# A change to a kernel

A Trainium2 kernel in raw Bass. Each change is traced through the code before it is run; then its result is given, and at the end why.

## The inputs

From the reference program:

~~~python
D_MODEL = 1024
BATCH = 1
SEQ = 1024
DEPTH = 2
GRID_W = 64
CTX_LEN = 256
F32 = jnp.float32
ALPHA = (2.0 * DEPTH) ** 0.25
BETA = (8.0 * DEPTH) ** -0.25
LN_EPS = 1e-5
NORM_EPS = 1e-6
NEG = -1e30
GLA_HEADS = 4
GLA_DK = 64
GLA_DV = 128
GLA_RANK = 16
GLA_TAU = 16.0
GLA_CHUNK = 64
NA_HEADS = 8
NA_DH = 64
NA_KH = 8
NA_KW = 16
ML_HEADS = 4
ML_DQK = 64
ML_DV = 128
ML_CHUNK = 64
SW_HEADS = 8
SW_KV_HEADS = 2
SW_DH = 64
SW_WINDOW = 128
SW_BLOCK = 128
ROPE_BASE = 10000.0
GLA_W = GLA_HEADS * GLA_DV
NA_W = NA_HEADS * NA_DH
ML_W = ML_HEADS * ML_DV
SW_W = SW_HEADS * SW_DH
EVEN_SPLITS = (GLA_HEADS * GLA_DK, GLA_HEADS * GLA_DK, GLA_W, GLA_W, 2 * GLA_RANK, NA_W, NA_W, NA_W, NA_W)
ODD_SPLITS = (ML_HEADS * ML_DQK, ML_HEADS * ML_DQK, ML_W, ML_W, 4 * ML_HEADS, SW_W, SW_KV_HEADS * SW_DH, SW_KV_HEADS * SW_DH, SW_W)
EVEN_IN = sum(EVEN_SPLITS)
ODD_IN = sum(ODD_SPLITS)
EVEN_OUT = GLA_W + NA_W
ODD_OUT = ML_W + SW_W
N_EVEN = (DEPTH + 1) // 2
N_ODD = DEPTH // 2
def setup_inputs(seed: int = 0) -> dict:
    key = jax.random.key(seed)
    ks = jax.random.split(key, 20)
    def nrm(k, shape, scale):
        return jax.random.normal(k, shape, F32) * scale
    ml_base = jnp.stack([jnp.full((ML_HEADS,), -1.0, F32), jnp.linspace(3.0, 6.0, ML_HEADS, dtype=F32)])
    return {
        'x': nrm(ks[0], (BATCH, SEQ, D_MODEL), 1.0),
        'c': nrm(ks[1], (BATCH, D_MODEL), 1.0),
        'ctx': nrm(ks[2], (BATCH, CTX_LEN, D_MODEL), 1.0),
        'c_ctx': nrm(ks[3], (D_MODEL,), 1.0),
        'w_ada': nrm(ks[4], (DEPTH, D_MODEL, 3 * D_MODEL), 0.5 * D_MODEL ** -0.5),
        'b_ada': nrm(ks[5], (DEPTH, 3 * D_MODEL), 0.02),
        'ln_g': 1.0 + nrm(ks[6], (DEPTH, D_MODEL), 0.02),
        'ln_b': nrm(ks[7], (DEPTH, D_MODEL), 0.02),
        'w_in_even': nrm(ks[8], (N_EVEN, D_MODEL, EVEN_IN), D_MODEL ** -0.5),
        'w_out_even': nrm(ks[9], (N_EVEN, EVEN_OUT, D_MODEL), BETA * EVEN_OUT ** -0.5),
        'gla_gate_w': nrm(ks[10], (N_EVEN, 2, GLA_RANK, GLA_HEADS * GLA_DK), GLA_RANK ** -0.5),
        'gla_gate_b': 2.0 + nrm(ks[11], (N_EVEN, 2, GLA_HEADS * GLA_DK), 0.1),
        'gla_norm_g': 1.0 + nrm(ks[12], (N_EVEN, GLA_W), 0.02),
        'na_rpb': nrm(ks[13], (N_EVEN, NA_HEADS, 2 * NA_KH - 1, 2 * NA_KW - 1), 0.1),
        'w_in_odd': nrm(ks[14], (N_ODD, D_MODEL, ODD_IN), D_MODEL ** -0.5),
        'w_out_odd': nrm(ks[15], (N_ODD, ODD_OUT, D_MODEL), BETA * ODD_OUT ** -0.5),
        'ml_gate_b': ml_base[None, None] + nrm(ks[16], (N_ODD, 2, 2, ML_HEADS), 0.1),
        'ml_norm_g': 1.0 + nrm(ks[17], (N_ODD, ML_W), 0.02),
        'sw_sink': nrm(ks[18], (N_ODD, SW_HEADS), 0.5),
    }
def setup_inputs(seed=0):
    import zlib
    import numpy as np
    out = dict(_drawn_inputs(seed))
    spreads = {}
    factors = {'ctx': 3.936,
     'c_ctx': 3.433,
     'b_ada': 6.716,
     'gla_gate_w': 4.282,
     'gla_gate_b': 8.0,
     'gla_norm_g': 38.57,
     'na_rpb': 64.0,
     'ml_norm_g': 60.042,
     'sw_sink': 64.0}
    for name, (base, spread) in spreads.items():
        noise = np.random.default_rng([zlib.crc32(name.encode()), seed]).standard_normal(out[name].shape)
        drawn = base * np.exp(spread * noise) if base else spread * noise
        out[name] = jnp.asarray(drawn.astype(out[name].dtype))
    for name, factor in factors.items():
        out[name] = (out[name] * factor).astype(out[name].dtype)
    return out
~~~

## The kernel

This version passes the check below. Parts that the changes do not touch are left out, as marked.

~~~python
from collections import namedtuple
from contextlib import ExitStack
import numpy as np
import concourse.bass as bass
from concourse import mybir
ALU = mybir.AluOpType
ACT = mybir.ActivationFunctionType
AX_X = mybir.AxisListType.X
F32 = mybir.dt.float32
P = 128
D = 1024
KT = D // P
LAT = 1024
CTX = 256
T = CTX + LAT
NT = T // P
# ... lines 17 to 22 left out
CHUNK = 64
GRID_W = 64
ROWS = LAT // GRID_W
DH = 64
QSCALE = DH ** -0.5
# ... lines 28 to 44 left out
VG = 8 * 3 + CT
GATE_ROWS = 64
WBUFS = 5
CHUNKS_ALL = [(0, CTX), (CTX, 512), (CTX + 512, 512)]
CHUNKS_LAT = CHUNKS_ALL[1:]
# ... lines 50 to 55 left out
CONST_W = _off
# ... lines 57 to 104 left out
    out, done, other = [], 0, 0
# ... lines 106 to 130 left out
    slots, passed, done, out = sum(s[0] != "softmax" for s in main), 0, 0, []
# ... lines 132 to 138 left out
def project(kind, dest, chunks):
    out = []
    for t0, n in chunks:
        bank, stage = Slot(), Slot()
        out += [("mm", kind, dest, t0, n, bank, stage, part) for part in range(4)]
        if dest in ("rq", "kk") and t0 >= CTX:
            out.append(("rope", kind, dest, t0, n, Slot(), stage))
    if dest == "v":
        out += [("vgather", kind[1], g, Slot()) for g in range(-(-VG // 4))]
    return out
# ... lines 149 to 151 left out
def values(group, j):
    return project((group, j, "v0"), "vt", [(t0, 2 * P) for t0 in range(0, T, 2 * P)])
# ... lines 154 to 161 left out
        turns = [("ptrans", *named(x), g) for g in range(len(turn_groups(named(x)[1])))] if 0 <= x < n else []
# ... lines 163 to 171 left out
    out, at = [], 0
    for j in range(4):
        last = j == 3
        to = len(steps) if last else (j + 1) * per
        weave = interleave if l else alternate
        out += weave([s for step in steps[at:to] for s in step], fills[j])
        at = to
# ... lines 179 to 212 left out
def ada(l, tiles):
    out = []
    for x in range(0, len(tiles), 4):
        fs = tuple(tiles[x:x + 4])
# ... lines 217 to 225 left out
def norm(l, ci):
# ... lines 227 to 230 left out
    for f in range(KT + 1):
        if f < KT:
            out.append(("scale", l, ci, f))
        if f and l == 0:
            out.append(("next", ci, f - 1))
    return out
def qkv(group, j, chunks_q=CHUNKS_ALL):
    out = []
    for w in ("q", "k", "v") if group == "na" else ("q", "k"):
        out += project((group, j, w), w, chunks_q if w == "q" else CHUNKS_ALL)
    return out if group == "na" else out + values(group, j)
def between(products, extra):
    ends = [i + 1 for i, s in enumerate(products)
            if s[0] != "mm" and (i + 1 == len(products) or products[i + 1][0] == "mm")
            or s[0] == "mm" and s[7] == 3 and (i + 1 == len(products) or products[i + 1][0] == "mm")]
    out, at, used = [], 0, 0
    for n, e in enumerate(ends):
        out += products[at:e]
        at = e
        while used < (n + 1) * len(extra) // len(ends):
            out.append(extra[used])
# ... lines 252 to 264 stand in the diff
    fills = [between(qkv("na", j + 1), ada(1, range(8 * j, 8 * j + 8))) for j in range(3)] + [sum(gates[9:18], [])]
    s += attention(0, fills, [sum(gates[3 * j:3 * j + 3], []) for j in range(3)])
    s += sum(gates[18:], [])
    s += out_projection(0, 0, CHUNKS_ALL[:2])
    rest = out_projection(0, 1, CHUNKS_ALL[2:])
    s += rest[:7] + [("column_sum", 0, 0), ("column_sum", 0, 1)] + interleave(norm(0, 0) + norm(0, 1), rest[7:])
    ready, rest = [], []
    for kind, dest, chunks in ((("gates",), "gates", CHUNKS_ALL), (("ml", 0, "q"), "q", CHUNKS_LAT),
                               (("ml", 0, "k"), "k", CHUNKS_ALL)):
        ready += project(kind, dest, chunks[:-1])
        rest += project(kind, dest, chunks[-1:])
        if dest == "gates":
            rest.append(("rows",))
    s += ready[:8] + [("column_sum", 0, 2)] + interleave(norm(0, 2), ready[8:]) + rest
    s += values("ml", 0)
    s += [("rows_exp",)]
    s += [("rows_turn", t, Slot()) for t in range(NT)]
    fill = project(("ml", 1, "q"), "q", CHUNKS_LAT) + project(("ml", 1, "k"), "k", CHUNKS_ALL)
    fill += values("ml", 1)
# ... lines 284 to 295 left out
    for st in s:
# ... lines 297 to 304 left out
        at = {"mm": 5, "rope": 5, "ada": 3, "ada_turn": 3, "lin_turn": 2, "rows_turn": 2, "vgather": 3}.get(st[0])
        if at is not None and st[at] is not None:
            fresh = st[at] not in banks
            st[at] = banks.setdefault(st[at], len(banks))
            if fresh:
                u = st[at]
                b = 0 if single is not None else 1 - max(newest, key=lambda k: BANK_TURN[k]) if newest else 0
                BANK_OF[u], FORMER[u] = b, newest.get(b)
                newest[b], BANK_TURN[b] = u, u
        if st[0] in ("mm", "rope"):
            staged = st[2] == "gate" or (st[2] in ("rq", "kk") and st[3] >= CTX)
            st[6] = stages.setdefault(st[6], len(stages)) if staged else None
        out.append(tuple(st))
# ... lines 318 to 327 stand in the diff
RESID = [s for s in SCHEDULE if s[0] == "mm" and s[2] == "out" and s[7] == 0]
RESID_AT = {(s[1][1], s[1][2], s[3]): i for i, s in enumerate(RESID)}
STAGED = {s[6]: s for s in SCHEDULE if s[0] == "mm" and s[7] == 0 and s[6] is not None}
def pair_slot(kind):
    order = [("gla", 0), ("gla", 1), ("na", 0), ("na", 1), ("na", 2), ("na", 3), ("ml", 0), ("ml", 1),
             ("sw", 0), ("sw", 1), ("sw", 2), ("sw", 3)]
    n = order.index(kind[:2])
    return n % 2, (order[n - 2] if n >= 2 else None)
def readers(pair):
    if pair[0] in ("gla", "ml"):
        return [("lin_pe", pair[0] == "ml", pair[1]), ("lin_dve", pair[0] == "ml", pair[1])]
    return [("att_pe", int(pair[0] == "sw"), pair[1])]
def before(uid, n=1):
# ... lines 341 to 343 left out
def turn_banks():
    out, newest = {}, {}
    for s in SCHEDULE:
        if s[0] == "ptrans":
# ... lines 348 to 351 left out
def turned_by(uid, hh):
    return max(g for g, group in enumerate(turn_groups(unit_of(uid))) for item in group if item and item[0] == hh)
class Counts:
    def __init__(self, known, sems):
        self.known, self.sems, self.now, self.new = known, sems, {}, {}
    def up(self, name, *keys, by=1):
        self.now[name] = self.now.get(name, 0) + by
        for key in keys:
            assert key not in self.new, key
            self.new[key] = (name, self.now[name])
        return self.sems[name], by
    def at(self, key):
        name, value = self.known[key] if self.known is not None else ("vector_done", 1)
# ... lines 365 to 371 stand in the diff
    with ExitStack() as stack:
        def sb(name, shape):
            return stack.enter_context(nc.sbuf_tensor(name, shape, F32))
        def bank(name, n=1):
            return stack.enter_context(nc.psum_tensor(name, [P, n * 512], F32))
        sems = {n: stack.enter_context(nc.semaphore(n)) for n in SEMS}
        c = Counts(known, sems)
        at, up = c.at, c.up
        hT = sb("hT", [P, KT, T])
        yT = sb("yT", [P, KT, T])
        weights = sb("weights", [P, WBUFS, KT, P])
        pair = sb("pair", [P, 2, 2 * T + VG * P])
        kvT = sb("kvT", [P, T])
        kvV = sb("kvV", [P, NT, P])
        consts = sb("consts", [P, CONST_W])
        tables = sb("tables", [P, max(TABLES_W, 2 * BIAS)])
        cols = sb("cols", [P, COLS_W])
        mods = sb("mods", [P, 2, 24, 2])
        vstage = sb("vstage", [P, 2, 512])
        work = sb("work", [P, 4100 + 2 * T + P + 512])
        gate_w = sb("gate_w", [P, 512])
# ... lines 393 to 397 left out
        SC = bank("scores", 2)
# ... lines 399 to 401 left out
        TP = [turned[:, 0:512], turned[:, 512:1024]]
        OV = mixed[:, 0:512]
        MI = mixed[:, 512:1024]
        PJ = [bank("proj0"), mixed[:, 1024:1536]]
# ... lines 406 to 412 left out
        def pq(slot):
            return pair[:, slot, 0:T]
        def pk(slot):
# ... lines 416 to 475 left out
        def lin(at, n=2):
# ... lines 477 to 507 left out
        state = [work[:, 26 * P + d * VW:26 * P + (d + 1) * VW] for d in range(2)]
        osum = [work[:, 26 * P + 2 * VW:26 * P + 2 * VW + 512], work[:, 6788:7300]]
        x_stage = [work[:, 0:512], work[:, 512:1024]]
        sq_stage = [work[:, 1024:1536], work[:, 1536:2048]]
        mean_neg, rstd = work[:, 2048:2560], work[:, 2560:3072]
        def two(ap):
            return ap.rearrange("p (h n) -> p h n", h=2)
        def y_tiles(q):
            lo, hi = q["t"]
            y = yT[:, 2 * q["p"]:2 * q["p"] + 2, :].rearrange("p h (t n) -> p h t n", n=P)
            return y[:, :, lo:hi + 1:hi - lo, :]
        def chunk_no(t0):
            return [x[0] for x in CHUNKS_ALL].index(t0)
        def sum_bank(t0):
            return [SC[:, 0:512], SC[:, 512:1024], TP[0][:, :]][chunk_no(t0)]
# ... lines 523 to 533 stand in the diff
            return order[n - 1] if n else None
        def total(t0, n):
            return kvV[:, :, :].rearrange("p t n -> p (t n)")[:, t0:t0 + n]
        def tail(l, ci):
            return (l, ci) == (1, 2)
        def square_bank(ci):
            return [MI, OV, TP[1]][ci]
        def step_before(q, first=0, by=1):
            n = q["p"] * (NT - first) + q["i"] - first - by
            return None if n < 0 else (q["l"], n // (NT - first), n % (NT - first) + first)
        def first_wanted(l):
            return CT if l else 0
        block = stack.enter_context(nc.Block())
        @block.sync
        def _(sp):
            for name, dst, src in (("cols", cols[:, :], a["cols"]), ("ident", consts[:, 0:P], a["consts"][:, 0:P])):
                sp.dma_start(dst, src).then_inc(*up(f"{name}_loaded", ("loaded", name), by=16))
            sent = [0, 0]
            def load_weights(upto):
                while sent[0] < min(upto, len(PLAN)):
                    n = sent[0]
                    if n >= WBUFS:
                        sp.wait_ge(*at(("weight_used", n - WBUFS)))
                    sp.dma_start(weights[:, n % WBUFS, :, :], a["weights"][n]).then_inc(
                        *up(f"weight_loaded{n % WBUFS}", ("weight", n), by=16))
                    sent[0] += 1
            def load_bias(j, hh):
                if j >= 1:
                    sp.wait_ge(*at(("softmax_dve", ("att", 0, j - 1, 7))))
                sp.dma_start(tables[:, hh * BIAS:(hh + 1) * BIAS], a["bias"][2 * j + hh]).then_inc(
                    *up(f"bias_loaded{hh}", ("bias", j, hh), by=16))
# ... lines 565 to 584 stand in the diff
                        if i >= 2:
                            sp.wait_ge(*at(("resid_used", i - 2)))
                        if f == 0 and t0 == (CTX if l else 0):
                            sp.wait_ge(*at(("att_pe", l, 3)))
                            sp.wait_ge(*at(("y_turned", l, 7)))
                            if l:
                                for ci in range(1, 3):
                                    sp.wait_ge(*at(("spill", ci)))
                        src = a["x1T"] if l else a["xT"]
                        sp.dma_start(x_stage[i % 2][:, 0:n], src[f, :, t0:t0 + n]).then_inc(
                            *up(f"residual_loaded{i % 2}", ("resid", i), by=16))
                        sent[1] += 1
                    if s[2] != "lr":
                        load_weights(WEIGHT_AT[s[1]] + WBUFS)
# ... lines 599 to 602 left out
                if s[0] == "centre" and s[1:] == (0, 0, 0):
                    sp.wait_ge(*at(("softmax_dve", ("att", 0, 3, 7))))
                    sp.dma_start(tables[:, 0:TABLES_W], a["tables"]).then_inc(*up("tables_loaded", ("tables",), by=16))
            for ci in range(3):
                sp.wait_ge(*at(("spill", ci)))
            sp.wait_ge(*at(("stored", 1)))
            sp.wait_ge(*at(("stored", 2)))
        @block.tensor
        def _(pe):
            def done(ins, *keys):
                ins.then_inc(*up("tensor_done", *keys))
# ... lines 614 to 636 stand in the diff
                pe.wait_ge(*at(("total", l, KT - 1, t0)))
                done(nc.tensor.matmul(sum_bank(t0)[:, 0:n], const("ones"), total(t0, n), start=True, stop=True,
                                      skip_group_check=True), ("sum", l, t0))
            def s_mm(kind, dest, t0, n, u, stage, part):
                w = WEIGHT_AT.get(kind)
                src = yT if dest == "out" else hT
                if part == 0:
                    pe.wait_ge(*at(("lr_loaded",) if dest == "lr" else ("weight", w)))
                    wait_bank(pe, u)
                    if dest == "vt":
                        pe.wait_ge(*at(("weight", w + 1)))
                    if dest == "gates":
                        pe.wait_ge(*at(("h1", chunk_no(t0))))
                    if dest == "out" and kind[2] == 0:
                        for f in range(KT):
                            early = early_gate(kind[1], f)
                            pe.wait_ge(*at(("y_turned", kind[1], f) if early else ("gated", kind[1], f, t0)))
                if dest in ("vt", "vv"):
                    runs = [(x, k) for x in range(n // P) for k in range(KT)]
                    lo, hi = sorted((w % WBUFS, (w + 1) % WBUFS))
                    for x, k in runs[part * len(runs) // 4:(part + 1) * len(runs) // 4]:
                        tokens = hT[:, k, t0 + x * P:t0 + (x + 1) * P]
                        if dest == "vt":
                            last = nc.tensor.matmul(PJ[BANK_OF[u]][:, 2 * x * P:2 * (x + 1) * P], tokens,
                                                    weights[:, lo:hi + 1:hi - lo, k, :], start=(k == 0), stop=(k == KT - 1))
                        else:
                            last = nc.tensor.matmul(PJ[BANK_OF[u]][:, x * P:(x + 1) * P], tokens,
                                                    weights[:, w % WBUFS, k, :], start=(k == 0), stop=(k == KT - 1))
                    if part == 3:
                        used = [w, w + 1] if dest == "vt" else [w]
                        done(last, ("proj", u), *[("weight_used", x) for x in used if LAST_CHUNK[kind] == t0])
# ... lines 668 to 675 stand in the diff
                        continue
                    last = nc.tensor.matmul(PJ[BANK_OF[u]][:, 0:n], weights[:, w % WBUFS, k, :], src[:, k, t0:t0 + n],
                                            start=(k == 0), stop=(k == KT - 1))
                if part == 3:
                    done(last, ("proj", u), *([("weight_used", "lr" if dest == "lr" else w)] if LAST_CHUNK[kind] == t0 else []))
            def s_centre(l, ci, f):
                if not tail(l, ci):
                    return
                t0, n = CHUNKS_ALL[ci]
                pe.wait_ge(*at(("square", l, ci, f)))
                done(nc.tensor.matmul(square_bank(ci)[:, 0:n], const("ones"), total(t0, n) if f == 0 else
                                      sq_stage[f % 2][:, 0:n], start=(f == 0), stop=(f == KT - 1),
                                      skip_group_check=True),
                     ("square_used", l, ci, f), *([("square_sum", l, ci)] if f == KT - 1 else []))
            def s_square_sum(l, ci):
                if tail(l, ci):
                    return
                t0, n = CHUNKS_ALL[ci]
                pe.wait_ge(*at(("square_used", l, ci, KT - 1)))
                done(nc.tensor.matmul(square_bank(ci)[:, 0:n], const("ones"), total(t0, n), start=True, stop=True,
                                      skip_group_check=True), ("square_sum", l, ci))
# ... lines 697 to 701 left out
            def s_vgather(j, g, u):
# ... lines 703 to 705 left out
                for x in range(4 * g, min(4 * g + 4, VG)):
                    tokens = value_tokens(x)
                    w = tokens.free_size()
                    last = nc.tensor.transpose(PJ[BANK_OF[u]][0:w, x % 4 * P:(x % 4 + 1) * P], tokens, ident)
                done(last, ("proj", u), *([("v_gathered", j)] if 4 * g + 4 >= VG else []))
            def s_scores(uid, unit):
                _, l, j, i = uid
                if i == 0:
                    for w in (("rq",) if l else ("q", "k", "v")):
                        pe.wait_ge(*at(("filled", "sw" if l else "na", j, w)))
                    if l:
                        pe.wait_ge(*at(("filled", "sw", 0, "kk")))
                        pe.wait_ge(*at(("filled", "sw", 0, "vv")))
# ... lines 719 to 727 left out
                for part in ("ctx", "lat") if unit.ctx_first else ("lat", "ctx"):
                    if part == "lat" and not unit.nk:
                        continue
                    for hh in range(2):
                        rows = slice(hh * DH, (hh + 1) * DH)
                        q = unit_queries(pq(att_slot(l, j))[rows, :], unit)
                        keys = kvT[rows, :] if l else pk(att_slot(l, j))[rows, :]
                        to = score_bank[hh]
                        if part == "lat":
                            last = nc.tensor.matmul(to[:, lat_lo:lat_lo + unit.nk], q, unit_keys(keys, unit),
                                                    start=True, stop=True)
                        else:
                            last = nc.tensor.matmul(to[:, ctx_lo:ctx_lo + CTX], q, keys[:, 0:CTX],
                                                    start=True, stop=True)
                done(last, ("scores", uid))
            def s_ptrans(uid, unit, g):
# ... lines 744 to 747 left out
                for x, item in enumerate(group):
                    to = TP[g % 2][:, x * P:(x + 1) * P]
                    if item is None:
                        pe.wait_ge(*at(("sums_wide", uid)))
                        last = nc.tensor.transpose(to, sums_wide[uid[3] % 2], ident)
# ... lines 753 to 755 left out
                    last = nc.tensor.transpose(to[0:w, :], prob[uid[3] % 2][hh][:, o:o + w], ident)
                done(last, ("turned", uid, g))
            def s_pv(uid, unit):
# ... lines 759 to 764 left out
                nch = len(unit.chunks)
                for x, (o, w, place) in enumerate(unit.chunks):
                    for hh in range(2):
                        rows, at_col = slice(hh * DH, (hh + 1) * DH), (hh * nch + x) * P
                        last = nc.tensor.matmul(OV[rows, 0:P], vals[0:w, place, rows],
                                                prob_t[i % 2][0:w, at_col:at_col + P], start=(x == 0),
                                                stop=(x == nch - 1))
                done(last, ("pv", uid), *([("att_pe", l, j)] if i == N_UNITS[l] - 1 else []))
            def s_gate0(t):
# ... lines 774 to 779 stand in the diff
                                      start=True, stop=True), ("gate", t))
            def s_lin_scale(q):
                l, p, i = q["l"], q["p"], q["i"]
                if i == 0:
                    for w in ("q", "k", "v0"):
                        pe.wait_ge(*at(("filled", "ml" if l else "gla", p, w)))
                    if l:
                        pe.wait_ge(*at(("rows_turned", NT - 1)))
                        pe.wait_ge(*at(("tables",)))
                    else:
                        pe.wait_ge(*at(("g", NT - 1)))
# ... lines 791 to 821 left out
                for x in range(2):
                    last = turn_keys(x, OV[:, x * P:(x + 1) * P])
                done(last, ("scale", l, p, i))
            def s_lin_attend(q):
# ... lines 826 to 829 left out
                for x, t in enumerate(q["t"]):
                    for half in range(2):
                        a, b = x * P + half * CHUNK, t * P + half * CHUNK
                        for h in range(2):
                            r = slice(h * DH, (h + 1) * DH)
                            if l:
                                keys, queries = (ap(lin_slot(l, p))[r, b:b + CHUNK] for ap in (pk, pq))
                            else:
                                keys, queries = (ap[r, a:a + CHUNK] for ap in (kin, buf(q, "qin")))
                            last = nc.tensor.matmul((OV, MI)[h][half * CHUNK:(half + 1) * CHUNK,
                                                                    256 + x * CHUNK:256 + (x + 1) * CHUNK],
                                                    keys, queries, start=True, stop=True)
                done(last, ("attend", l, p, i))
            def s_lin_inside(q):
# ... lines 844 to 848 left out
                for h in range(2):
                    for x, t in enumerate(q["t"]):
                        o = (2 * h + x) * CHUNK
                        for half in range(2):
                            r = slice(half * CHUNK, (half + 1) * CHUNK)
                            last = nc.tensor.matmul(out_of(l, h, x)[r, :], buf(q, "at")[r, o:o + CHUNK],
# ... lines 855 to 857 left out
            def s_lin_chunk(q, n):
# ... lines 859 to 867 left out
                if q["wanted"]:
# ... lines 869 to 872 left out
                    for x, d in enumerate(q["d"]):
                        half = n if d == 0 else 1 - n
                        o = x * P + half * CHUNK
                        for h in range(2):
                            r = slice(h * DH, (h + 1) * DH)
                            last = nc.tensor.matmul(out_of(l, h, x)[half * CHUNK:(half + 1) * CHUNK, :],
# ... lines 879 to 883 left out
                for x, (d, t) in enumerate(zip(q["d"], q["t"])):
                    half = n if d == 0 else 1 - n
                    r = slice(half * CHUNK, (half + 1) * CHUNK)
                    for h in range(2):
                        o = x * P + h * DH
                        last = nc.tensor.matmul(TP[half][h * DH:(h + 1) * DH, P:P + vw], buf(q, "kd")[r, o:o + DH],
                                                pv(slot)[r, t, h, 0:vw], start=True, stop=True)
                done(last, ("update", l, p, i, n))
            def s_lin_turn(q, u):
# ... lines 893 to 895 left out
                for x in range(4):
                    xs = slice(x * P, (x + 1) * P)
                    last = nc.tensor.transpose(PJ[BANK_OF[u]][:, xs], osum[i % 2][:, xs], ident)
                done(last, ("proj", u), ("osum_used", l, p, i))
            def s_rows_turn(t, u):
                if t == 0:
                    pe.wait_ge(*at(("rows_act",)))
                    pe.wait_ge(*at(("rows_dve",)))
                wait_bank(pe, u)
                for i, k in enumerate((0, 6, 7)):
                    last = nc.tensor.transpose(PJ[BANK_OF[u]][:, i * GATE_ROWS:(i + 1) * GATE_ROWS],
# ... lines 907 to 913 stand in the diff
                    "lin_inside": s_lin_inside, "lin_chunk": s_lin_chunk, "lin_turn": s_lin_turn, "rows_turn": s_rows_turn,
                    "column_sum": s_column_sum, "centre": s_centre, "square_sum": s_square_sum}
            for s in SCHEDULE:
                if s[0] in part:
                    part[s[0]](*s[1:])
        @block.vector
        def _(dve):
            V = nc.vector
            def link(ins, *keys):
                ins.then_inc(*up("vector_done", *keys))
                dve.wait_ge(*c.last("vector_done"))
            def s_setup():
# ... lines 926 to 935 left out
            def s_ada(l, fs, u):
                dve.wait_ge(*at(("ada", l, fs[0])))
                if ada_before(l, fs):
                    dve.wait_ge(*at(("ada_turn", *ada_before(l, fs))))
                link(V.tensor_copy(ada_rows, ada_bank(fs, u)), ("rows_copied", l, fs[0]),
                     *([("proj_free", u)] if u is not None else []))
            def s_ada_turn(l, fs, u):
                dve.wait_ge(*at(("ada_turn", l, fs[0])))
# ... lines 944 to 956 left out
            def s_mm(kind, dest, t0, n, u, stage, part):
# ... lines 958 to 960 left out
                if dest == "vv":
                    dve.wait_ge(*at(("proj", u)))
                    dve.wait_ge(*at(("sum", 0, CTX + 512)))
# ... lines 964 to 1105 left out
                link(V.tensor_tensor(two(buf(q, "at")), of_two(2), other, ALU.mult),
                     ("attend_done", l, p, i))
# ... lines 1108 to 1159 left out
            def s_rows():
# ... lines 1161 to 1177 left out
                first, then = slice(CTX - 1, None, -1), slice(T - 1, CTX - 1, -1)
# ... lines 1179 to 1218 left out
            def s_next(ci, f):
# ... lines 1220 to 1222 left out
                link(V.tensor_scalar(hT[:, f, t0:t0 + n], yT[:, f, t0:t0 + n], mods[:, 1, 8 + f, w:w + 1],
                                     mods[:, 1, f, w:w + 1], ALU.mult, ALU.add),
                     *([("h1", ci)] if f == KT - 1 else []))
            part = {"setup": s_setup, "ada": s_ada, "ada_turn": s_ada_turn,
                    "modulate": s_modulate, "mm": s_mm,
                    "rope": s_rope, "vgather": s_vgather, "softmax": s_softmax, "ptrans": s_ptrans, "pv": s_pv,
                    "gate0": s_gate0, "lin_scale": s_lin_scale, "lin_mul": s_lin_mul,
                    "lin_attend": s_lin_attend, "lin_chunk": s_lin_chunk, "lin_out": s_lin_out, "lin_norm": s_lin_norm, "rows": s_rows,
                    "centre": s_centre, "square_sum": s_square_sum, "scale": s_scale, "next": s_next}
            for s in SCHEDULE:
                if s[0] in part:
                    part[s[0]](*s[1:])
        @block.scalar
        def _(act):
            def link(ins, *keys):
                ins.then_inc(*up("scalar_done", *keys))
                act.wait_ge(*c.last("scalar_done"))
            def run(out, in_, func, keys=(), **kw):
                link(nc.scalar.activation(out, in_, func, **kw), *keys)
            def s_setup():
# ... lines 1243 to 1248 stand in the diff
                ps = PJ[BANK_OF[u]][:, 0:n]
                if dest == "out":
                    i = RESID_AT[(kind[1], kind[2], t0)]
                    act.wait_ge(*at(("resid", i)))
                    run(x_stage[i % 2][:, 0:n], x_stage[i % 2][:, 0:n], ACT.Copy, [("resid_scaled", i)], scale=ALPHA)
                    return
                if dest == "vv" or dest == "vt" and kind[0] == "gla":
                    return
                act.wait_ge(*at(("proj", u)))
                if dest == "vt":
# ... lines 1259 to 1261 left out
                    run(value_tiles(kind, t0), two_tiles(u), ACT.Copy,
                        [("proj_free", u)] + ([("filled", *kind)] if t0 + n == T else []))
                    return
                if stage is not None:
                    if stage >= 2:
                        act.wait_ge(*at(("stage_used", stage - 2)))
                    else:
                        act.wait_ge(*at(("weight_used", "lr")))
# ... lines 1270 to 1274 left out
                    else:
                        run(st, ps, ACT.Copy, [("staged", stage), ("proj_free", u)],
                            scale=QSCALE if dest == "rq" else 1.0)
# ... lines 1278 to 1281 left out
                elif dest == "gates":
                    act.wait_ge(*at(("spill", chunk_no(t0))))
# ... lines 1284 to 1288 left out
                elif dest == "v":
# ... lines 1290 to 1295 left out
                    for c, (c0, nc_) in enumerate(KEY_COLS):
                        last = c == 3
# ... lines 1298 to 1303 left out
                else:
# ... lines 1305 to 1307 left out
                    dst = (pq if dest == "q" else pk)(slot)[:, t0:t0 + n]
                    if kind[0] == "na" and dest == "q" and t0 >= CTX:
                        dst, ps = by_box(pq(slot), t0, n, True), by_box(ps, 0, n, False)
                    scaled = dest == ("k" if kind[0] == "ml" else "q")
                    run(dst, ps, ACT.Copy, [("proj_free", u)] + ([("filled", *kind)] if t0 + n == T else []),
                        scale=QSCALE if scaled else 1.0)
# ... lines 1314 to 1339 left out
            def s_lin_scale(q):
                l, p, i = q["l"], q["p"], q["i"]
                act.wait_ge(*at(("scale", l, p, i)))
# ... lines 1343 to 1345 left out
                elif p:
                    for d in range(2):
                        act.wait_ge(*at(("state", l, 0, NT - 1, 0, d)))
# ... lines 1349 to 1370 left out
            def s_lin_turn(q, u):
                l, p, i = q["l"], q["p"], q["i"]
                act.wait_ge(*at(("proj", u)))
                for h in range(2):
                    f = 2 * p + h
                    keys = []
                    if h:
                        keys = [("proj_free", u)]
# ... lines 1379 to 1392 left out
            def s_rows_turn(t, u):
                act.wait_ge(*at(("proj", u)))
                src = PJ[BANK_OF[u]][:, 0:3 * GATE_ROWS].rearrange("p (i g r) -> p i g r", i=3, g=2)[:, :, :, 0:4]
# ... lines 1396 to 1398 left out
            def s_centre(l, ci, f):
                t0, n = CHUNKS_ALL[ci]
# ... lines 1401 to 1403 left out
                run(sq_stage[f % 2][:, 0:n] if f else total(t0, n), hT[:, f, t0:t0 + n], ACT.Square, [("square", l, ci, f)])
            def s_rstd(l, ci):
                n = CHUNKS_ALL[ci][1]
                act.wait_ge(*at(("square_sum", l, ci)))
                run(rstd[:, 0:n], square_bank(ci)[:, 0:n], ACT.Ln, scale=1.0 / D, bias=col("eps", 0))
                run(rstd[:, 0:n], rstd[:, 0:n], ACT.Exp, [("rstd", l, ci)], scale=-0.5)
            def s_scale(l, ci, f):
                t0, n = CHUNKS_ALL[ci]
                act.wait_ge(*at(("scaled", l, ci, f)))
                run(yT[:, f, t0:t0 + n], hT[:, f, t0:t0 + n], ACT.Identity, [("x_after", l, ci, f)],
                    scale=col("ln_g", l * 8 + f), bias=col("ln_b", l * 8 + f))
                if f % 2:
                    dst, lo = (a["out"], t0 - CTX) if l else (a["x1T"], t0)
                    act.dma_start(dst[f - 1:f + 1, :, lo:lo + n].rearrange("k p n -> p k n"),
# ... lines 1418 to 1424 stand in the diff
            for s in SCHEDULE:
                if s[0] in part:
                    part[s[0]](*s[1:])
        @block.gpsimd
        def _(pool):
            def s_mm(kind, dest, t0, n, u, stage, part):
                if dest != "out" or part != 3:
                    return
# ... lines 1433 to 1438 left out
                pool.tensor_tensor(total(t0, n), hT[:, 0, t0:t0 + n] if f == 1 else total(t0, n), hT[:, f, t0:t0 + n],
                                   ALU.add).then_inc(*up("pool_done", ("total", l, f, t0)))
            def s_ptrans(uid, unit, g):
                if uid[1] and g == len(turn_groups(unit)) - 1:
# ... lines 1443 to 1448 left out
                    pool.tensor_tensor(sums, sums, unit_tokens(yT[:, 4 + j, :], unit), ALU.mult).then_inc(
# ... lines 1450 to 1459 left out
            part = {"mm": s_mm, "ptrans": s_ptrans}
# ... lines 1461 to 1508 left out
def weight_tiles(w):
# ... lines 1510 to 1514 left out
        for to, fr in starts:
            out[:, to:to + width] = src[:, fr:fr + width]
        return out
    def columns(kind):
        k = kind[0]
        if k == "ada":
            return wa[kind[1]][:, kind[2] * P:(kind[2] + 1) * P]
        if k == "lr":
            return spread(we, [(0, 1536), (16, 1552)], 16)
        if k == "gates":
            return spread(wod, [(0, 1536), (64, 1540), (32, 1544), (96, 1548)], 4)
        if k in ("gla", "ml"):
            src, p = (we if k == "gla" else wod), kind[1]
            o = {"q": p * P, "k": 256 + p * P, "v0": 512 + 256 * p, "v1": 640 + 256 * p}[kind[2]]
            return src[:, o:o + P]
        if k == "na":
            o = {"q": 1568, "k": 2080, "v": 2592}[kind[2]] + kind[1] * P
            return we[:, o:o + P]
        if k == "sw":
            if kind[2] == "q":
                return wod[:, 1552 + order[kind[1] * P:(kind[1] + 1) * P]]
            o = {"k": 2064, "v": 2192}[kind[2]]
            return wod[:, o:o + P]
        if k == "gate":
            l, f = kind[1], kind[2]
            if f < 4:
                return (wod if l else we)[:, 1024 + f * P:1024 + (f + 1) * P]
            if l == 0:
                return we[:, 3104 + (f - 4) * P:3104 + (f - 3) * P]
# ... lines 1544 to 1550 stand in the diff
        (kr0, nr), (kc0, nc) = KEY_ROWS[r], KEY_COLS[c]
        q_r, q_c = np.divmod(np.arange(P), BOX_C)
        q_r, q_c = (q_r + r * BOX_R)[:, None], (q_c + c * BOX_C)[:, None]
        k_r, k_c = np.divmod(np.arange(nr * nc), nc)
        k_r, k_c = (k_r + kr0)[None], (k_c + kc0)[None]
        r_lo, c_lo = np.clip(q_r - 4, 0, ROWS - 8), np.clip(q_c - 8, 0, GRID_W - 16)
        ok = (k_r >= r_lo) & (k_r < r_lo + 8) & (k_c >= c_lo) & (k_c < c_lo + 16)
        d_r, d_c = np.clip(k_r - q_r + 7, 0, 14), np.clip(k_c - q_c + 15, 0, 30)
        lo = o + (CTX if r else 0)
        out[:, :, lo:lo + nr * nc] = np.where(ok[None], rpb[:, d_r, d_c], np.float32(NEG))
    return out
def layouts(w):
    cols = np.zeros((P, COLS_W), np.float32)
# ... lines 1564 to 1566 left out
    put("b_ada", w["b_ada"].reshape(2 * 24, P).T)
    put("ln_g", w["ln_g"].reshape(2 * KT, P).T)
# ... lines 1569 to 1580 left out
    gate_w = np.zeros((P, 512), np.float32)
# ... lines 1582 to 1586 left out
    weights, lr_w = weight_tiles(w)
    return {"consts": constants(), "cols": cols, "gate_w": gate_w, "tables": layer1_tables(),
            "bias": bias_tables(w["na_rpb"][0]), "weights": weights, "lr_w": lr_w, "xT": np.ascontiguousarray(xT)}
def declare(nc, arrays):
    a = {n: nc.dram_tensor(f"in_{n}", v.shape, F32, kind="ExternalInput").ap() for n, v in arrays.items()}
    a["x1T"] = nc.dram_tensor("x1T", (KT, P, T), F32, kind="Internal").ap()
# ... lines 1593 to 1605 left out
~~~

## The check

Each version is built for the chip and then run in the instruction-level simulator with its race detector on. The run must end, and the outputs must be finite and agree with the reference within bounds. A version can fail by a data race, a semaphore race, a deadlock, NaN or inf, wrong values, a read of memory that it has not written, or a refusal by the build. The simulator fills memory that was never written with NaN and refuses most reads of bytes that still belong to an earlier tile.

## Change 1, to the kernel above

~~~diff
--- before.py
+++ after.py
@@ -252,13 +252,14 @@
             used += 1
     return out
 def make_schedule():
-    s, early = [("setup",)], project(("lr",), "lr", CHUNKS_ALL)
+    s, depth = [("setup",)], 0
     for x in range(0, KT, 2):
         s += [("ada", 0, ada_first(x), None), ("ada_turn", 0, ada_first(x), None), ("modulate", x), ("modulate", x + 1)]
-        if x:
-            s += [early[x // 2 - 1], early[4 + x // 2 - 1]]
-    s += [early[3], early[7]]
-    s += early[8:] + between(qkv("gla", 0), [("gate0", t) for t in range(NT)])
+        while depth < (x + 1 if x + 2 < KT else KT):
+            s.append(("early", depth))
+            depth += 1
+    s += [("early_copy",)] + project(("lr",), "lr", CHUNKS_ALL)
+    s += between(values("gla", 0), [("gate0", t) for t in range(NT)])
     s += interleave(scan(0, 0), qkv("gla", 1))
     s += interleave(scan(0, 1), between(qkv("na", 0), ada(0, range(16, 24))))
     gates = [project(("gate", 0, f), "gate", [c]) for f in range(8) for c in CHUNKS_ALL]
@@ -318,10 +319,11 @@
     return out
 BANK_OF, FORMER, BANK_TURN, BEFORE_ATT = {}, {}, {0: -1, 1: -2}, {}
 SCHEDULE = make_schedule()
-PLAN = []
+FIRST = [("ada", 0, _f) for _s in SCHEDULE if _s[0] == "ada" and _s[3] is None for _f in _s[2]]
+PLAN = [("gla", 0, "q"), ("gla", 0, "k")]
 for _s in SCHEDULE:
     for _k in [("ada", _s[1], _f) for _f in _s[2]] if _s[0] == "ada" else [_s[1]] if _s[0] == "mm" else []:
-        if _k != ("lr",) and _k not in PLAN:
+        if _k not in FIRST and _k != ("lr",) and _k not in PLAN:
             PLAN += [_k, (*_k[:2], "v1")] if _k[2:] == ("v0",) else [_k]
 WEIGHT_AT = {k: n for n, k in enumerate(PLAN)}
 LAST_CHUNK = {s[1]: s[3] for s in SCHEDULE if s[0] == "mm"}
@@ -365,7 +367,7 @@
         return self.sems[name], value
     def last(self, name):
         return self.sems[name], self.now[name]
-SEMS = (["pool_done", "tensor_done", "vector_done", "scalar_done", "constants_loaded", "cols_loaded", "ident_loaded", "lr_loaded", "tables_loaded",
+SEMS = (["first_loaded0", "first_loaded1", "first_loaded2", "first_loaded3", "pool_done", "tensor_done", "vector_done", "scalar_done", "constants_loaded", "cols_loaded", "ident_loaded", "lr_loaded", "tables_loaded",
          "residual_loaded0", "residual_loaded1", "bias_loaded0", "bias_loaded1"]
         + ["spilled0", "spilled1", "spilled2", "stored1", "stored2"] + [f"x_loaded{k}" for k in range(KT)] + [f"weight_loaded{i}" for i in range(WBUFS)])
 def build(nc, a, known):
@@ -523,11 +525,18 @@
         ada_rows = work[:, 6400:6400 + P]
         cond_wide = work[:, 6528:6784].rearrange("p (k n) -> p k n", n=32)
         def ada_bank(fs, u):
-            if u is None:
-                return (MI, OV, TP[0], TP[1])[fs[0] // 2][:, 0:P]
-            return PJ[BANK_OF[u]][:, 0:P]
+            return SC[:, 512:512 + P] if u is None else PJ[BANK_OF[u]][:, 0:P]
         def ada_turn_bank(fs, u):
-            return SC[:, fs[0] // 2 * P:(fs[0] // 2 + 1) * P] if u is None else PJ[BANK_OF[u]][:, 0:P]
+            return SC[:, 512 + P:512 + 2 * P] if u is None else PJ[BANK_OF[u]][:, 0:P]
+        first_at = ([yT[:, :, :].rearrange("p k t -> p (k t)")[:, x * D:(x + 1) * D] for x in range(8)]
+                    + [work[:, x * D:(x + 1) * D] for x in range(4)]
+                    + [pair[:, 1, x * D:(x + 1) * D] for x in range(4)])
+        def first_weights(n):
+            return first_at[n].rearrange("p (k n) -> p k n", k=KT)
+        def early_bank(w, t0):
+            if t0 == 0:
+                return SC[:, 0:CTX] if w == "q" else SC[:, CTX:2 * CTX]
+            return ((MI, OV) if w == "q" else TP)[chunk_no(t0) - 1][:, :]
         def ada_before(l, fs):
             order = [(s[1], s[2][0]) for s in SCHEDULE if s[0] == "ada"]
             n = order.index((l, fs[0]))
@@ -565,20 +574,22 @@
             def load_x(k):
                 if k < KT:
                     sp.dma_start(hT[:, k, :], a["xT"][k]).then_inc(*up(f"x_loaded{k}", ("x", k), by=16))
+            for g in range(4):
+                for n in range(4 * g, 4 * g + 4):
+                    sp.dma_start(first_weights(n), a["weights"][len(PLAN) + n]).then_inc(
+                        *up(f"first_loaded{g}", ("first", n), by=16))
+                load_x(2 * g)
+                load_x(2 * g + 1)
+                if g == 0:
+                    load_weights(2)
+            sp.dma_start(vstage[:, 0, 0:256], a["lr_w"]).then_inc(*up("lr_loaded", ("lr_loaded",), by=16))
+            for name, dst, src in (("gate_w", gate_w[:, :], a["gate_w"]),
+                                   ("consts", consts[:, P:CONST_W], a["consts"][:, P:CONST_W])):
+                sp.dma_start(dst, src).then_inc(*up("constants_loaded", ("loaded", name), by=16))
             load_weights(WBUFS)
-            load_x(0)
-            load_x(1)
-            sp.dma_start(vstage[:, 0, 0:256], a["lr_w"]).then_inc(*up("lr_loaded", ("lr_loaded",), by=16))
             for s in SCHEDULE:
-                if s[0] == "ada":
+                if s[0] == "ada" and s[3] is not None:
                     load_weights(WEIGHT_AT[("ada", s[1], s[2][0])] + WBUFS)
-                    if s[3] is None:
-                        load_x(s[2][1] + 1)
-                        load_x(s[2][1] + 2)
-                    if s[3] is None and s[2][1] == KT - 1:
-                        for name, dst, src in (("gate_w", gate_w[:, :], a["gate_w"]),
-                                               ("consts", consts[:, P:CONST_W], a["consts"][:, P:CONST_W])):
-                            sp.dma_start(dst, src).then_inc(*up("constants_loaded", ("loaded", name), by=16))
                 if s[0] == "mm" and s[7] == 0:
                     if s[2] == "out":
                         l, f, t0, n, i = s[1][1], s[1][2], s[3], s[4], sent[1]
@@ -614,23 +625,41 @@
             def s_setup():
                 pe.wait_ge(*at(("cond",)))
             def s_ada(l, fs, u):
-                ns = [WEIGHT_AT[("ada", l, f)] for f in fs]
-                for n in ns:
-                    pe.wait_ge(*at(("weight", n)))
-                if u is not None:
+                if u is None:
+                    tiles_of = [first_weights(FIRST.index(("ada", l, f))) for f in fs]
+                    for f in fs:
+                        pe.wait_ge(*at(("first", FIRST.index(("ada", l, f)))))
+                    if ada_before(l, fs):
+                        pe.wait_ge(*at(("mods", *ada_before(l, fs))))
+                    used = []
+                else:
+                    ns = [WEIGHT_AT[("ada", l, f)] for f in fs]
+                    tiles_of = [weights[:, n % WBUFS, :, :] for n in ns]
+                    for n in ns:
+                        pe.wait_ge(*at(("weight", n)))
                     wait_bank(pe, u)
+                    used = [("weight_used", n) for n in ns]
                 for k in range(KT):
-                    for g, n in enumerate(ns):
+                    for g, tile in enumerate(tiles_of):
                         last = nc.tensor.matmul(ada_bank(fs, u)[32 * g:32 * (g + 1), :], cond_wide[:, k, :],
-                                                weights[:, n % WBUFS, k, :], start=(k == 0), stop=(k == KT - 1))
-                done(last, ("ada", l, fs[0]), *[("weight_used", n) for n in ns])
+                                                tile[:, k, :], start=(k == 0), stop=(k == KT - 1))
+                done(last, ("ada", l, fs[0]), *used)
+            def s_early(k):
+                pe.wait_ge(*at(("modulated", k)))
+                for n, w in enumerate(("q", "k")):
+                    if k == 0:
+                        pe.wait_ge(*at(("weight", n)))
+                    for t0, m in CHUNKS_ALL:
+                        last = nc.tensor.matmul(early_bank(w, t0), weights[:, n, k, :], hT[:, k, t0:t0 + m],
+                                                start=(k == 0 and (w == "q" or t0 > 0)), stop=(k == KT - 1),
+                                                skip_group_check=True)
+                    if k == KT - 1:
+                        done(last, ("early", w), ("weight_used", n))
             def s_ada_turn(l, fs, u):
                 pe.wait_ge(*at(("loaded", "ident")))
                 pe.wait_ge(*at(("rows_copied", l, fs[0])))
                 if u is not None:
                     wait_bank(pe, u)
-                elif fs[0]:
-                    pe.wait_ge(*at(("mods", l, fs[0] - 2)))
                 done(nc.tensor.transpose(ada_turn_bank(fs, u), ada_rows, ident), ("ada_turn", l, fs[0]))
             def s_column_sum(l, ci):
                 t0, n = CHUNKS_ALL[ci]
@@ -668,8 +697,7 @@
                     return
                 for k in range(2 * part, 2 * part + 2):
                     if dest == "lr":
-                        if t0 <= CTX:
-                            pe.wait_ge(*at(("modulated", k)))
+                        pe.wait_ge(*at(("modulated", k)))
                         rows = slice(32 * (k % 3), 32 * (k % 3 + 1))
                         last = nc.tensor.matmul(PJ[BANK_OF[u]][rows, 0:n], vstage[:, 0, 32 * k:32 * (k + 1)],
                                                 src[:, k, t0:t0 + n], start=(k < 3), stop=(k >= KT - 3))
@@ -774,6 +802,8 @@
                 if t == 0:
                     pe.wait_ge(*at(("filled_lr",)))
                     pe.wait_ge(*at(("loaded", "consts")))
+                    for w in ("q", "k"):
+                        pe.wait_ge(*at(("filled", "gla", 0, w)))
                 if t >= 2:
                     pe.wait_ge(*at(("g", t - 2)))
                 done(nc.tensor.matmul(SC[:, t % 2 * 512:t % 2 * 512 + 512], kvT[0:97, t * P:(t + 1) * P], gate_w[0:97, :],
@@ -907,7 +937,7 @@
                                                yT[0:GATE_ROWS, k, t * P:(t + 1) * P],
                                                ident[0:GATE_ROWS, 0:GATE_ROWS])
                 done(last, ("proj", u))
-            part = {"setup": s_setup, "ada": s_ada, "ada_turn": s_ada_turn,
+            part = {"setup": s_setup, "ada": s_ada, "ada_turn": s_ada_turn, "early": s_early,
                     "mm": s_mm, "rope": s_rope, "vgather": s_vgather, "scores": s_scores,
                     "ptrans": s_ptrans, "pv": s_pv, "gate0": s_gate0,
                     "lin_scale": s_lin_scale, "lin_attend": s_lin_attend,
@@ -1243,6 +1273,12 @@
                 nc.scalar.preload_act_table_set("natural_log_exp_and_others")
                 act.wait_ge(*at(("loaded", "cols")))
                 run(rstat[:, :], col("cond", 0, 16), ACT.Exp, [("cond_exp",)], scale=-1.0)
+            def s_early_copy():
+                for w in ("q", "k"):
+                    act.wait_ge(*at(("early", w)))
+                    for t0, n in CHUNKS_ALL:
+                        run((pq if w == "q" else pk)(0)[:, t0:t0 + n], early_bank(w, t0), ACT.Copy,
+                            [("filled", "gla", 0, w)] if t0 + n == T else [], scale=QSCALE if w == "q" else 1.0)
             def s_mm(kind, dest, t0, n, u, stage, part):
                 if part != 3:
                     return
@@ -1418,7 +1454,7 @@
                                   yT[:, f - 1:f + 1, t0:t0 + n]).then_inc(
                         *up(f"stored{ci}" if l else f"spilled{ci}",
                             *([("stored" if l else "spill", ci)] if f == KT - 1 else []), by=16))
-            part = {"setup": s_setup, "mm": s_mm, "softmax": s_softmax, "ptrans": s_ptrans,
+            part = {"setup": s_setup, "early_copy": s_early_copy, "mm": s_mm, "softmax": s_softmax, "ptrans": s_ptrans,
                     "gate0": s_gate0, "lin_scale": s_lin_scale, "lin_square": s_lin_square, "lin_turn": s_lin_turn,
                     "rows": s_rows, "rows_exp": s_rows_exp, "rows_turn": s_rows_turn,
                     "centre": s_centre, "rstd": s_rstd, "scale": s_scale}
@@ -1544,7 +1580,7 @@
             return wod[:, 2320 + order[(f - 4) * P:(f - 3) * P]]
         return (wo_o if kind[1] else wo_e)[:, kind[2] * P:(kind[2] + 1) * P]
     lr = columns(("lr",))[:, 0:32].reshape(KT, P, 32).transpose(1, 0, 2).reshape(P, KT * 32)
-    return np.stack([columns(k).reshape(KT, P, P).transpose(1, 0, 2) for k in PLAN]), np.ascontiguousarray(lr)
+    return np.stack([columns(k).reshape(KT, P, P).transpose(1, 0, 2) for k in PLAN + FIRST]), np.ascontiguousarray(lr)
 def bias_tables(rpb):
     out = np.zeros((8, P, BIAS), np.float32)
     for (r, c), o in BIAS_OF.items():
~~~

### Trace

1. The diff, hunk by hunk.
- make_schedule: the lr steps are no longer woven into the ada loop. ("early", 0..7), ("early_copy",), lr and values("gla", 0) replace them.
- PLAN: FIRST holds 16 layer-0 ada tiles. PLAN starts with gla 0 q and k, at indices 0 and 1.
- SEMS: adds first_loaded0..3.
- Banks: ada_bank and ada_turn_bank move to SC[:, 512:640] and SC[:, 640:768]. first_at covers yT, work and pair slot 1. early_bank covers SC[:, 0:512], MI, OV and TP.
- Sync: 16 first loads in four groups, x loads and `load_weights(2)` between them, then lr_w, gate_w, consts and the other weights.
- Tensor: s_ada gets a first branch, s_early is new, the mods wait moves, the lr wait becomes unconditional, and gate0 waits for q and k.
- Scalar: s_early_copy is added. Both part tables get their entries, and weight_tiles stacks PLAN + FIRST.

2. Schedule trips. At x=0 the limit is 1, giving early 0. At x=2 it is 3, giving early 1 and 2. At x=4 it is 5, giving 3 and 4. At x=6, `x + 2 < KT` is 8 < 8, false, so the limit is 8, giving 5, 6 and 7. Each early k waits for `("modulated", k)`, and modulate k stands earlier (modulates 0..3 precede early 2, 0..7 precede early 7). Could the tensor engine block the vector engine here? The ada and ada_turn of those columns are issued before early, so no cycle forms.

3. PSUM for early. q and k of the context share SC[:, 0:512]. Does the k group lose q's sum? At k=0, q at t0=0 has start true and clears the bank's bits. k at t0=0 has `w == "q" or t0 > 0` false, so it has no start and overwrites columns 256:512, whose bits are clear. The Trainium skill's PSUM page gives this idiom: first_mm only on the first matmul of the bank, with disjoint columns. At k=3 and k=7 no start is set and all columns accumulate. The latent chunks use MI, OV, TP[0] and TP[1], one bank each and 512 columns. The sums hold.

4. Bank SC[:, 512:1024]. Ada writes 0:128 of it, the vector engine copies it, and the transpose waits for `("rows_copied", l, fs[0])` before writing 128:256. The next ada waits for `("mods", *ada_before(l, fs))`. For x=2 that names (0, first tile of the x=0 call), the same key form as the removed `("mods", l, fs[0] - 2)`. So the tensor engine does not rewrite this bank before the mods step is complete. That step's own lines are left out. Early matmuls touch SC[:, 0:512] and other banks, so they do not meet the vector engine here.

5. Early to its readers. `done(last, ("early", w), ("weight_used", n))` fires at k=7 on the last chunk. For q it fires before k's matmul into the shared SC bank at k=7. Does the scalar read of q's context in SC[:, 0:256] meet the tensor engine writing SC[:, 256:512]? s_early_copy waits for `("early", "q")` only before its first copy. At k=7 the tensor order is q chunks 0, 1, 2, increment, then k chunk 0 into SC[:, 256:512]. Nothing makes that k write wait for the scalar copy, and nothing makes the scalar copy wait for it. The two engines access one bank and all quadrants. The PSUM page says that a pair on one bank and quadrant raises PSUM_COLLISION even at disjoint columns. This is an unordered bank conflict. With q's increment seen, the copy starts while k's 256-column matmul runs right behind.

6. Is that order closed elsewhere? The q copy is first in `for w in ("q", "k")`, with `CHUNKS_ALL[0]` = (0, 256) first. The scalar engine's other work before it is s_setup, since modulate, ada and early have no scalar entries. It therefore stands waiting. The wait for `("early", "k")` comes only after all three q copies. Nothing closes the pair.

7. First loads and semaphores. Group 0 issues four DMAs, each `up(f"first_loaded{g}", ("first", n), by=16)`, giving values 16, 32, 48 and 64 on one semaphore. No wait stands between them. s_ada waits for each key, 16 first. Can other increments meet the wait for 16? The DMA page says DMAs in flight on one semaphore can fill each other's count. The waits 16, 32 and 48 are ambiguous, but 64 follows before any matmul, so the bytes are safe. As a rule on semaphores alone it is still a wait that different increments can meet. In the printed lines weight, residual and bias semaphores have one DMA in flight, and the spill, store and constants waits that can be seen take the final count.

8. Bounds of first_at. yT holds 8·1280 = 10240 columns against 8192 used. work uses 0:4096 of 7300, below ada_rows at 6400 and cond_wide at 6528. pair slot 1 uses 4096 of 2·1280 + VG·128, where VG is at least 24, so at least 5632. The state at work 3328 overlaps tile 11. Whether the vector setup writes there is in lines left out. Later printed users follow lr, which waits for modulated 0..7 and so for every ada matmul.

9. Weights. PLAN[0:2] are q and k, loaded by `load_weights(2)`. `load_weights(WBUFS)` reaches index 4 without a wait. v0 and v1 of gla 0 are 2 and 3, so the first values step asks up to 7 and waits for weight_used 0 and 1, posted by s_early at k=7. Tile n of FIRST is row len(PLAN)+n, which agrees with the stack. No deadlock.

10. gate0. SC[:, 0:512] is rewritten at t=0 after `("filled", "gla", 0, w)` for both. Those keys come with the copies at t0+n = 1280, the last of each three, and the scalar chain waits after each. MI, OV and TP are first rewritten by the scan, after gate0 on the tensor queue. This closes. pq(0) and pk(0) are slot 0, the one that pair_slot gives gla 0.

11. Weighing. Two faults remain. Group waits at 16, 32 and 48 on a semaphore with four DMAs in flight are met at the very first ada, on every schedule, before any early step. The SC bank pair of step 5 comes only after all eight modulates. Which one is reported depends on whether the detector objects to an intermediate wait backed by a final one. The first is met earliest and matches a semaphore race exactly, so it leads, with the bank conflict as second choice.

Verdict before the run: it fails with a semaphore race (chance of passing: 17 in 100).

### Result

The version failed with a semaphore race.

~~~text
SemaphoreRace: PE (I-416) waits for semaphore $100 first_loaded0 >= 16, which can be met by SP (I-54) (incremented it to 16) and also by SP (I-57) (incremented it to 64): on hardware the wait may pass after either.
~~~

## Trying a fix

Step 7 found this: PE I-416 waits for first_loaded0 >= 16, which SP I-54 or I-57 can meet, the latter at 64. One wait on the group's last key, 64, counts all four loads. Step 5's bank conflict is mended too: both early sums finish before copying.

~~~diff
--- before.py
+++ after.py
@@ -628,6 +628,5 @@
                 if u is None:
                     tiles_of = [first_weights(FIRST.index(("ada", l, f))) for f in fs]
-                    for f in fs:
-                        pe.wait_ge(*at(("first", FIRST.index(("ada", l, f)))))
+                    pe.wait_ge(*at(("first", FIRST.index(("ada", l, fs[-1])))))
                     if ada_before(l, fs):
                         pe.wait_ge(*at(("mods", *ada_before(l, fs))))
@@ -1275,6 +1274,6 @@
                 run(rstat[:, :], col("cond", 0, 16), ACT.Exp, [("cond_exp",)], scale=-1.0)
             def s_early_copy():
+                act.wait_ge(*at(("early", "k")))
                 for w in ("q", "k"):
-                    act.wait_ge(*at(("early", w)))
                     for t0, n in CHUNKS_ALL:
                         run((pq if w == "q" else pk)(0)[:, t0:t0 + n], early_bank(w, t0), ACT.Copy,
~~~

FIRST keeps the order of fs, so each call's last tile has the group's final value, 64, and no other DMA raises that semaphore. The tensor engine posts k after q, so the scalar wait covers both sums and adds no cycle. The main risk is in left-out lines: vector setup may write work or pair slot 1 under the staged tiles. Chance of passing: 70 in 100.

The patched version passed the check.

The run confirms that the reported race is gone; the patched version was not run on a chip. The first hunk drops only intermediate waits, since 64 already guarded every matmul; for the reported race it therefore only quiets the check, and the tensor engine starts its matmuls under the same condition as before. The second closes step 5's bank conflict but was not tested alone. It gives up the overlap of q's latent copies with k's last matmuls. One semaphore for each first load would also cure the race.

## Why change 1 failed

The deciding rule comes from the message and from the DMA page: with several DMAs in flight on one semaphore, an intermediate count does not tell which bytes have landed. Before the change the printed weight loads had one DMA in flight on each semaphore.

By the code only the checker objects to these waits: the full sum was awaited before any matmul, so no tile could be read early. The failing form on a chip is not run.

The trace in hindsight. Step 7 decided it, and its remark that 64 is awaited before any matmul also holds.

The result closes step 11's doubt: the checker objects to an intermediate wait even with the final one behind it.

Step 5's second fault, the scalar copy of q's context beside k's matmul into the same bank, is not shown by this message. The patched version lacks it: every copy now follows the wait for `("early", "k")`. By the PSUM page that pair could have harmed a chip (not run). Steps 4 and 8 left the mods step and the vector setup open, since those lines are left out; the passing run reported no fault there.

To carry over. When a change puts several DMAs on one semaphore with no wait between them, check that every wait on it counts each increment that is ordered neither after the wait nor after the increments that the wait counts. A wait that leaves such an increment out is reported even if the full count is awaited right after.
